# A change to a kernel

A Trainium2 kernel in Tile. Each change is traced through the code before it is run; then its result is given, and at the end why.

## The inputs

From the reference program:

~~~python
D_MODEL = 1024
BATCH = 1
SEQ = 2048
DEPTH = 2
PLE_DIM = 256
RET_HEADS = 4
RET_HEAD_DIM = 128
SB_HEADS = 4
SB_HEAD_DIM = 128
RET_WIDTH = RET_HEADS * RET_HEAD_DIM
SB_WIDTH = SB_HEADS * SB_HEAD_DIM
EVEN_WIDTH = RET_WIDTH + SB_WIDTH
EVEN_PROJ = 4 * RET_WIDTH + 4 * SB_WIDTH
RET_CHUNK = 128
SB_BLOCK = 128
ROPE_BASE = 10000.0
RWKV_HEAD_DIM = 64
RWKV_HEADS = D_MODEL // RWKV_HEAD_DIM
DECAY_LORA = 64
ICLR_LORA = 64
VRES_LORA = 32
N_EVEN = (DEPTH + 1) // 2
N_ODD = DEPTH // 2
N_VRES = max(N_ODD - 1, 0)
RMS_EPS = 1e-6
GN_EPS = 1e-5
LNX_EPS = 64e-5
kernel_name = "hybrid_retention_stickbreak_rwkv7_ple"
_drawn_inputs = setup_inputs
def setup_inputs(seed: int = 0) -> dict:
    key = jax.random.key(seed)
    ks = jax.random.split(key, 32)
    nrm = lambda kk, shape, s: jax.random.normal(kk, shape, jnp.float32) * s
    uni = lambda kk, shape: jax.random.uniform(kk, shape, jnp.float32)
    D = D_MODEL
    return {
        "x": nrm(ks[0], (BATCH, SEQ, D), 1.0),
        "p": nrm(ks[1], (DEPTH, BATCH, SEQ, PLE_DIM), 1.0),
        "norm_gain": 1.0 + nrm(ks[2], (DEPTH, D), 0.1),
        "final_gain": 1.0 + nrm(ks[3], (D,), 0.1),
        "ple_proj": nrm(ks[4], (DEPTH, PLE_DIM, D), PLE_DIM ** -0.5),
        "ple_gate": nrm(ks[5], (DEPTH, D, D), D ** -0.5),
        "even_w_in": nrm(ks[6], (N_EVEN, D, EVEN_PROJ), D ** -0.5),
        "even_w_out": nrm(ks[7], (N_EVEN, EVEN_WIDTH, D), EVEN_WIDTH ** -0.5),
        "ret_gn_gain": 1.0 + nrm(ks[8], (N_EVEN, RET_WIDTH), 0.1),
        "odd_mu": uni(ks[9], (N_ODD, 6, D)),
        "odd_w_in": nrm(ks[10], (N_ODD, 4, D, D), D ** -0.5),
        "odd_w_out": nrm(ks[11], (N_ODD, D, D), D ** -0.5),
        "rwkv_w0": -6.0 + 5.0 * uni(ks[12], (N_ODD, D)),
        "rwkv_w1": nrm(ks[13], (N_ODD, D, DECAY_LORA), D ** -0.5),
        "rwkv_w2": nrm(ks[14], (N_ODD, DECAY_LORA, D), 0.1 * DECAY_LORA ** -0.5),
        "rwkv_a0": nrm(ks[15], (N_ODD, D), 0.1),
        "rwkv_a1": nrm(ks[16], (N_ODD, D, ICLR_LORA), D ** -0.5),
        "rwkv_a2": nrm(ks[17], (N_ODD, ICLR_LORA, D), 0.1 * ICLR_LORA ** -0.5),
        "rwkv_v0": 1.0 + nrm(ks[18], (N_VRES, D), 0.1),
        "rwkv_v1": nrm(ks[19], (N_VRES, D, VRES_LORA), D ** -0.5),
        "rwkv_v2": nrm(ks[20], (N_VRES, VRES_LORA, D), 0.1 * VRES_LORA ** -0.5),
        "rwkv_k_k": 0.85 + nrm(ks[21], (N_ODD, D), 0.1),
        "rwkv_k_a": 1.0 + nrm(ks[22], (N_ODD, D), 0.1),
        "rwkv_r_k": nrm(ks[23], (N_ODD, RWKV_HEADS, RWKV_HEAD_DIM), 0.1),
        "rwkv_lnx_gain": 1.0 + nrm(ks[24], (N_ODD, D), 0.1),
        "rwkv_lnx_bias": nrm(ks[25], (N_ODD, D), 0.02),
    }
def setup_inputs(seed=0):
    import zlib
    import numpy as np
    out = dict(_drawn_inputs(seed))
    spreads = {}
    factors = {'rwkv_w1': 8.0,
     'rwkv_w2': 8.0,
     'rwkv_a0': 3.966,
     'rwkv_a1': 3.974,
     'rwkv_a2': 4.009,
     'rwkv_lnx_bias': 8.0}
    for name, (base, spread) in spreads.items():
        noise = np.random.default_rng([zlib.crc32(name.encode()), seed]).standard_normal(out[name].shape)
        drawn = base * np.exp(spread * noise) if base else spread * noise
        out[name] = __import__('jax').numpy.asarray(drawn.astype(out[name].dtype))
    for name, factor in factors.items():
        out[name] = (out[name] * factor).astype(out[name].dtype)
    return out
~~~

## The kernel

This version passes the check below. Parts that the changes do not touch are left out, as marked.

~~~python
import math
from contextlib import ExitStack
import numpy as np
import concourse.bass as bass
import concourse.tile as tile
from concourse import mybir
F32 = mybir.dt.float32
F32R = mybir.dt.float32r
BF16 = mybir.dt.bfloat16
I32 = mybir.dt.int32
AF = mybir.ActivationFunctionType
ALU = mybir.AluOpType
PSUM = bass.MemoryType.PSUM
DRAM = bass.MemoryType.DRAM
P = 128
D = 1024
S = 2048
NB = D // P
HT = 1024
NHALF = S // HT
TB = 512
NTB = HT // TB
NTT = HT // P
RH = 4
SH = 4
NH = 16
C = 64
PA = 5
PB = 3
PC = 20
PD = 5
LOAD = 2.0
ORDER = ["gggggqkvpqkvbqpvbqpvbqpbqpbbqb", "qbbbbbbbbbqpbqpkqpkqgqpgvqpgvgvgvg"]
COST = {"q": 1.4, "g": 0.9, "k": 0.45, "v": 0.7}
RATIO = 1.0
PRE = [2.0, 2.0, 4.0]
RATIO_B = 0.95
SIDE = 2
LEAD = {"v": 300, "b": 300}
LEADS = [2000, 2000]
PLE = 256
EARLY = 5
GATES = [["0", "1", "", "23"], ["0", "1", "23", ""]]
ATTN_STEPS = [1, 3]
GROUPS_OUT = [3, 3, 2]
GROUPS_PLE = [2, 2, 2, 2]
GROUPS_R = [2, 1, 1, 1, 1, 1, 1]
# ... lines 48 to 58 left out
C_LOW = 512
# ... lines 60 to 66 left out
V_G0, V_G1, V_GF, V_MU, V_W0, V_A0, V_KK, V_KA, V_RK, V_GN = 0, 1, 2, 3, 9, 10, 11, 12, 13, 14
V_N = 15
def constants():
    p = np.arange(P)
    c = np.zeros((P, C_N), np.float32)
    c[:, C_ID : C_ID + P] = np.eye(P)
    c[:, C_RET : C_RET + P] = p[:, None] <= p[None, :]
    c[:, C_SB : C_SB + P] = np.where(p[None, :] < p[:, None], 0.0, NEG)
    s, t = (p % C)[:, None], np.arange(C)[None, :]
    c[:, C_ST : C_ST + C] = s < t
    c[:, C_IN : C_IN + C] = s <= t
    c[:, C_LOW] = p % 32 >= 16
    c[:, C_SEL] = p < 64
    c[:, C_SEL + 1] = p >= 64
    g = 1.0 - 2.0 ** (-5.0 - np.arange(RH))
# ... lines 82 to 88 stand in the diff
    inv = (10000.0 ** (-np.arange(64) / 64)).astype(np.float32)
    ang = (np.arange(S, dtype=np.float32)[:, None] * inv[None, :]).astype(np.float64)
    rope = np.concatenate([np.cos(ang), -np.sin(ang), np.sin(ang)], 1).astype(np.float32)
    return c, rope, np.broadcast_to(np.eye(16, dtype=np.float32), (P, 16, 16))
def interleave(*gens):
    live = [[g, n] for g, n in gens]
    while live:
        for it in list(live):
            for _ in range(it[1]):
                try:
                    next(it[0])
                except StopIteration:
                    live.remove(it)
                    break
def merge(a, b, ratio, tc=None, ahead=0):
    live, t = [a, b], [0.0, 0.0]
    while any(live):
        n = 0 if live[0] and (not live[1] or t[0] <= t[1]) else 1
        try:
            if n and ahead:
                with tc.high_priority(offset=ahead):
                    c = next(live[n])
            else:
                c = next(live[n])
            t[n] += (c or 0.0) * (1.0, ratio)[n]
        except StopIteration:
            live[n] = None
class Trunk:
    def __init__(self, ctx, tc, ins, out):
# ... lines 118 to 128 left out
        nc.scalar.copy(self.identr, self.ident)
        self.sbmask = self.cst.tile([P, P], F32R, name="sbmask")
        nc.scalar.copy(self.sbmask, k[:, C_SB : C_SB + P])
# ... lines 132 to 135 left out
        self.ssacc = self.cst.tile([P, HT], F32, name="ssacc")
        self.gstate = self.dr.tile([P, RH, P], F32, name="gstate")
        self.sstate = self.dr.tile([P, NB, C], F32, name="sstate")
        self.pc = self.cst.tile([P, NB, HT // C], F32, name="pc")
        self.rs_kept = self.cst.tile([P, NHALF * NTT], F32, name="rs_kept")
        self.dd = {}
    def open_dense(self, es, beside=False, act="left"):
        pool = lambda name, bufs, **kw: es.enter_context(self.tc.tile_pool(name=name, bufs=bufs, **kw))
        side = {"side": "right"} if beside else {}
        self.wraw, wp = pool("wraw", 2, **side), pool("wp", 2 if beside else 5, **side)
# ... lines 146 to 150 left out
    def u(self, s):
        self.n += 1
        return f"{s}_{self.n}"
    def load_vectors(self):
# ... lines 155 to 168 left out
        v = self.cst.tile([P, n], F32, name="vec")
        with self.tc.tile_pool(name="vl", bufs=1) as vl, self.tc.tile_pool(name="vps", bufs=1, space=PSUM) as vps:
            t = vl.tile([n, P], F32, name="vrows")
            nc.gpsimd.memset(t, 0.0)
            for j, src in rows:
                nc.sync.dma_start(t[j * NB : j * NB + src.shape[0], :], src)
# ... lines 175 to 178 left out
        self.vec = v
        self.omu = self.cst.tile([P, 6 * NB], F32, name="omu")
        nc.vector.tensor_scalar(self.omu, v[:, V_MU * NB : (V_MU + 6) * NB], -1.0, 1.0, op0=ALU.mult, op1=ALU.add)
        self.oka = self.cst.tile([P, NB], F32, name="oka")
        nc.vector.tensor_scalar(self.oka, v[:, V_KA * NB : (V_KA + 1) * NB], -1.0, 1.0, op0=ALU.mult, op1=ALU.add)
    def col(self, which, b):
        return self.vec[:, which * NB + b : which * NB + b + 1]
    def split(self, src, hi, lo, lo_eng=None):
        nc = self.nc
        nc.scalar.copy(hi, src)
        (lo_eng or nc.vector).tensor_tensor(lo, src, hi.bitcast(F32), op=ALU.subtract)
    def weights(self, src, shape):
        nc = self.nc
        raw = self.wraw.tile(shape, F32, tag="wraw", name=self.u("wraw"))
        for dst, s in src(raw):
            nc.sync.dma_start(dst, s)
        wp = self.wps[0]
        self.wps = self.wps[1:] + [wp]
        hi = wp.tile(shape, F32R, tag="whi", name=self.u("whi"))
        lo = wp.tile(shape, F32R, tag="wlo", name=self.u("wlo"))
        self.split(raw, hi, lo, nc.gpsimd)
        return hi, lo
    def w_cols(self, w, c0, nb=NB, ncol=P):
        return self.weights(
            lambda raw: [(raw, w[:, c0 : c0 + ncol].rearrange("(b p) c -> p b c", p=P))], [P, nb, ncol]
        )
    def w_rows(self, w, b0, c0):
        return self.weights(
            lambda raw: [(raw, w[b0 * P : (b0 + 2) * P, c0 : c0 + 512].rearrange("(b p) c -> p b c", p=P))],
            [P, 2, 512],
        )
    def mm3(self, ps, a, b, first, last):
        nc = self.nc
        nc.tensor.matmul(ps, a[0], b[0], start=first, stop=False)
        nc.tensor.matmul(ps, a[0], b[1], start=False, stop=False)
        nc.tensor.matmul(ps, a[1], b[0], start=False, stop=last)
    def proj_T(self, w, acts, evac, psp, ts=range(NTB), t0=0):
        pss = {t: psp[t % len(psp)].tile([P, TB], F32, tag="proj", name=self.u("pj")) for t in ts}
        for d in range(NB):
            for t in ts:
                sl = slice((t - t0) * TB, (t - t0 + 1) * TB)
                self.mm3(
                    pss[t], (w[0][:, d, :], w[1][:, d, :]), (acts[d][0][:, sl], acts[d][1][:, sl]), d == 0, d == NB - 1
                )
            if d % 2 or len(ts) > 1:
                yield
        for t in ts:
            evac(t, pss[t])
        yield
    def proj_groups(self, sizes, load, acts, evacs, psp, ts=range(NTB)):
        ws, ob = {}, 0
        for n in sizes:
            obs = range(ob, ob + n)
            ob += n
            for k, t in enumerate(ts):
                for o in obs if k == 0 else range(ob, min(ob + 1, NB)):
                    if o not in ws:
                        ws[o] = load(o)
                for o in obs:
                    yield from self.proj_T(ws[o], acts, evacs(o), psp, ts=[t], t0=ts[0])
# ... lines 239 to 254 stand in the diff
                    )
                yield
            for j in range(2):
                evac(t0 + j, pss[j])
            yield
    def new_acts(self, nb=NB, n=HT):
        return [
            tuple(self.act.tile([P, n], F32R, tag="act", name=self.u("act")) for _ in range(2)) for _ in range(nb)
        ]
    def rsqrt(self, sb, src, scale, eps, n, tag):
        nc = self.nc
        v, y, h = [sb.tile([P, n], F32, tag=f"{tag}{j}", name=self.u(tag)) for j in range(3)]
        b = y.bitcast(I32)
        nc.vector.tensor_scalar(v, src, scale, eps, op0=ALU.mult, op1=ALU.add)
        nc.vector.tensor_scalar(h, src, -0.5 * scale, -0.5 * eps, op0=ALU.mult, op1=ALU.add)
        nc.vector.tensor_scalar(b, v.bitcast(I32), 1, None, op0=ALU.logical_shift_right)
        nc.vector.tensor_scalar(b, b, -1.0, float(0x5F3759DF), op0=ALU.mult, op1=ALU.add)
        for _ in range(3):
            nc.vector.tensor_tensor(v, y, y, op=ALU.mult)
            nc.vector.tensor_tensor(v, v, h, op=ALU.mult)
            nc.vector.scalar_tensor_tensor(y, v, 1.5, y, op0=ALU.add, op1=ALU.mult)
        return y
    def l0_norm(self, w):
        nc, tc = self.nc, self.tc
        self.hn = self.new_acts()
        self.xT = [self.dr.tile([P, HT], F32, name=self.u("xT")) for _ in range(NB)]
        with (
            tc.tile_pool(name="n0x", bufs=2, side="right") as sx,
            tc.tile_pool(name="n0", bufs=2, side="right") as sb,
            tc.tile_pool(name="n0p", bufs=1, space=PSUM, side="right") as psp,
        ):
            xs, st = [], sx.tile([P, NTT], F32, name="st", bufs=1)
            def load(t):
                xt = sx.tile([P, D], F32, tag="x", name=self.u("x"), bufs=NTT)
                r0 = w * HT + t * P
                nc.sync.dma_start(xt, self.i["x"][0, r0 : r0 + P, :])
                xs.append(xt)
            def stats(t):
                sq = sx.tile([P, D], BF16, tag="sq", name=self.u("sq"), bufs=1)
                nc.scalar.activation(sq, xs[t], AF.Square, accum_out=st[:, t : t + 1])
            def scales(tb):
                rs = self.rsqrt(sx, st[:, tb * 4 : tb * 4 + 4], 1.0 / D, RMS_EPS, 4, "rs")
                rbp = psp.tile([P, TB], F32, tag="rb", name=self.u("rbp"))
                for j in range(4):
                    nc.tensor.matmul(
                        rbp[:, j * P : (j + 1) * P],
                        rs[:, j : j + 1].to_broadcast([P, P]),
# ... lines 302 to 306 left out
                nc.scalar.copy(rb, rbp)
                return rb
            for t in range(4):
                load(t)
            if w == 0:
                vectors = self.load_vectors()
                next(vectors)
            for t in range(4):
                load(t + 4)
                stats(t)
            if w == 0:
                for _ in vectors:
                    pass
            for tb in range(NTB):
                rb = scales(tb)
                for d in range(NB):
                    if tb == 0 and d % 2:
                        stats(4 + d // 2)
                    xp = psp.tile([P, TB], F32, tag="xp", name=self.u("xp"), bufs=3)
                    for j in range(4):
                        nc.tensor.transpose(xp[:, j * P : (j + 1) * P], xs[tb * 4 + j][:, d * P : (d + 1) * P], self.ident)
# ... lines 328 to 334 left out
    def next_stats(self, w, sb, pt):
# ... lines 336 to 338 left out
        units, xs = [(t, q) for t in range(NTT) for q in range(2)], []
        def load(t, q):
            x = sb.tile([P, 4, P], F32, tag="nx", name=self.u("nx"))
            r0 = w * HT + t * P
            nc.sync.dma_start(x.rearrange("p a b -> p (a b)"), self.i["x"][0, r0 : r0 + P, q * TB : (q + 1) * TB])
            xs.append(x)
# ... lines 345 to 371 left out
    def l0_norm_next(self):
        nc, tc = self.nc, self.tc
        self.hn = self.new_acts()
        self.xT = [self.xnext[:, d] for d in range(NB)]
        with tc.tile_pool(name="n1", bufs=2, side="right") as sb:
# ... lines 377 to 385 left out
    def retention(self, w, pjs):
        nc, tc = self.nc, self.tc
        wi = self.i["even_w_in"][0]
        with ExitStack() as es:
            pool = lambda n, b, **kw: es.enter_context(tc.tile_pool(name=n, bufs=b, **kw))
            sb = pool("rt", 2)
            pj = [pjs] * 3 + [pool("rtj", 1, space=PSUM)]
# ... lines 393 to 401 left out
            def load(h):
                res = []
                for b0 in range(0, NB, 2):
                    res.append(
                        self.weights(
                            lambda raw: [
                                (
                                    raw[:, b, :].rearrange("p (s f) -> p s f", s=4),
                                    wi[(b0 + b) * P : (b0 + b + 1) * P, :].rearrange("p (s f) -> p s f", s=8)[
                                        :, 0:4, h * P : (h + 1) * P
                                    ],
                                )
                                for b in range(2)
                            ],
                            [P, 2, 512],
                        )
                    )
                return res
            def head(h, ws):
                on = sb.tile([P, NTT, P], F32, tag="on", name=self.u("on"))
                sg = sb.tile([P, NTT, P], F32, tag="sg", name=self.u("sg"))
# ... lines 423 to 453 left out
                    ob = po.tile([P, 2, P], F32, tag="ob", name=self.u("ob"))
# ... lines 455 to 491 left out
    def stick(self, w, pj):
        nc, tc, dd = self.nc, self.tc, self.dd
        wi = self.i["even_w_in"][0]
        with ExitStack() as es:
            pool = lambda n, b, **kw: es.enter_context(tc.tile_pool(name=n, bufs=b, **kw))
            sb = pool("sk", 2, side="right")
            def vproj():
                ws = [self.w_rows(wi, b0, 3072) for b0 in range(0, NB, 2)]
                dd["v", w] = self.dr.tile([2, P, NTT, 512], F32, name=self.u("dv"))
                def evac(t, ps):
                    vt = sb.tile([P, 2, 512], F32R, tag="pst", name=self.u("vt"))
                    self.split(ps, vt[:, 0], vt[:, 1])
                    for j in range(2):
                        nc.scalar.dma_start(dd["v", w][j, :, t], vt[:, j].bitcast(F32))
                yield from self.proj_N(ws, self.hn, evac, [pj])
            def proj(parts):
                for nm, h in parts:
                    c0 = {"k": 2560, "q": 2048, "g": 3584}[nm]
                    wt = self.w_cols(wi, c0 + h * P)
                    dd[nm, h, w] = self.dr.tile([1 if nm == "g" else 2, P, HT], F32, name=self.u("d" + nm))
                    def evac(t, ps):
                        dst = dd[nm, h, w]
                        sl = slice(t * TB, (t + 1) * TB)
                        st = sb.tile([P, 2, TB], F32R, tag="pst", name=self.u("pst"))
                        hi, lo = st[:, 0], st[:, 1]
                        if nm == "k":
                            self.split(ps, hi, lo)
                        elif nm == "q":
                            nc.scalar.activation(hi, ps, AF.Copy, scale=QK)
                            nc.vector.scalar_tensor_tensor(
                                lo, ps, QK, hi.bitcast(F32), op0=ALU.mult, op1=ALU.subtract
                            )
                        else:
                            nc.scalar.copy(hi.bitcast(F32), ps)
                        for j in range(dst.shape[0]):
                            nc.scalar.dma_start(dst[j, :, sl], st[:, j].bitcast(F32))
# ... lines 528 to 536 left out
    def attention(self, w, es):
# ... lines 538 to 540 left out
        sb = pool("at", 2)
# ... lines 542 to 545 left out
        def attn(h):
# ... lines 547 to 559 left out
            def unit(qp, g, st):
# ... lines 561 to 563 left out
                ts = slice(qp * 256, (qp + 1) * 256)
# ... lines 565 to 569 left out
                wt = []
# ... lines 571 to 580 left out
                    be = sb.tile([P, 512], F32, tag="be", name=self.u("be"), bufs=4)[:, :kw]
# ... lines 582 to 635 left out
    def tail(self, l, w, mixed, gates, resid, side=None, ts=range(NTB)):
        nc, tc, i = self.nc, self.tc, self.i
        w_out = i["even_w_out"][0] if l == 0 else i["odd_w_out"][0]
        with ExitStack() as es:
# ... lines 640 to 644 left out
            pj = pool("tlj", 3, space=PSUM, **end)
# ... lines 646 to 648 left out
            n, t0 = len(ts) * TB, ts[0] * TB
# ... lines 650 to 663 left out
            hs = [tuple(hp.tile([P, n], F32R, tag="hp", name=self.u("hp")) for _ in range(2)) for _ in range(NB)]
            def res_evac(ob):
                def evac(t, ps):
                    sl = slice(t * TB, (t + 1) * TB)
                    r = sb.tile([P, TB], F32, tag="r", name=self.u("r"))
                    nc.sync.dma_start(r, resid[ob][:, sl])
                    nc.vector.tensor_tensor(r, ps, r, op=ALU.add)
                    self.split(r, hs[ob][0][:, tok(t)], hs[ob][1][:, tok(t)], nc.gpsimd)
# ... lines 672 to 689 left out
            def load(ob):
                if l == 0:
                    h1.append(self.dr.tile([P, HT], F32, name=self.u("h1")))
                else:
                    h1.append(self.act.tile([P, n], F32, tag="act", name=self.u("h2")))
                wg = self.w_cols(i["ple_gate"][l], ob * P)
                wqs[ob] = self.w_cols(i["ple_proj"][l], ob * P, nb=2)
                return wg
            def ple_evac(ob):
                wq = wqs[ob]
                def evac(t, ps):
# ... lines 701 to 753 left out
    def finish(self, w, h, rs, tts, sb, pt):
        nc = self.nc
        def load(t, q):
            x = sb.tile([P, 4, P], F32, tag="fx", name=self.u("fx"), bufs=3)
            nc.sync.dma_start(x, h[:, 4 * q : 4 * q + 4, t * P : (t + 1) * P])
            return x
        units = [(t, q) for t in tts for q in range(2)]
        xs = [load(*units[0])]
# ... lines 762 to 774 left out
    def tail_lean(self, es, parts):
        nc, i = self.nc, self.i
        pool = lambda n, b, **kw: es.enter_context(self.tc.tile_pool(name=n, bufs=b, **kw))
        act, wp, self.wraw = [pool(n, b, side="right") for n, b in (("act", 8), ("wp", 2), ("wraw", 1))]
# ... lines 779 to 781 left out
        sb = pool("tl", 1)
        pj = pool("tlj", 2, space=PSUM, side="right")
        pp = pool("tlp", 1, space=PSUM, side="right")
        T = lambda tag, n=1: early.tile([P, TB], F32, tag=tag, name=self.u(tag), bufs=n)
        tok = lambda b: slice(b * TB, (b + 1) * TB)
        done = []
        def proj(wt, acts):
            ps = pj.tile([P, TB], F32, tag="proj", name=self.u("pj"))
# ... lines 790 to 805 left out
        def spread(staged):
            acts = []
# ... lines 808 to 812 left out
        def block(blk, staged, following):
# ... lines 814 to 816 left out
            wt = self.w_cols(w_out, 0)
# ... lines 818 to 820 left out
            for ob in range(NB):
                nwt = self.w_cols(w_out, (ob + 1) * P) if ob + 1 < NB else self.w_cols(i["ple_gate"][l], 0)
# ... lines 823 to 833 left out
                wt = nwt
# ... lines 835 to 846 left out
            hs = spread(staged)
            yield LOAD
            ahead = []
            for ob in range(NB):
                raw = sb.tile([P, 2, P], F32, tag="pwr", name=self.u("pw"))
                nc.sync.dma_start(raw, i["ple_proj"][l][:, ob * P : (ob + 1) * P].rearrange("(b p) c -> p b c", p=P))
                wq = [sb.tile([P, 2, P], F32R, tag=f"pw{j}", name=self.u("pw")) for j in range(2)]
                self.split(raw, wq[0], wq[1], nc.gpsimd)
                nwt = self.w_cols(i["ple_gate"][l], (ob + 1) * P) if ob + 1 < NB else None
# ... lines 856 to 861 left out
                wt = nwt
# ... lines 863 to 882 left out
        def keep(blk):
            w, t0 = blk[0][1], blk[1] * 4
# ... lines 885 to 887 left out
        def run():
            blocks = [(part, b) for part in parts for b in part[2]]
            staged, late = [gated(blocks[0], d, "go") for d in range(NB)], None
            for n, blk in enumerate(blocks):
                g = block(blk, staged, blocks[n + 1] if n + 1 < len(blocks) else None)
                k = 0
                while True:
                    try:
                        c = next(g)
                    except StopIteration as e:
                        staged = e.value
                        break
                    yield c
                    k += 1
                    if late and k == 12:
                        keep(late)
                        late = None
                if blk[0][0] == 1:
                    late = blk
            if late:
                yield
                keep(late)
        return run()
    def token_rstd(self, sb, psp, tag="pt", tts=range(NTT)):
        nc = self.nc
        ps = psp.tile([P, len(tts)], F32, tag=tag, name=self.u("ssp"))
# ... lines 914 to 916 left out
    def l1_proj(self, w, h1):
        nc, tc, i = self.nc, self.tc, self.i
        wi = i["odd_w_in"][0]
# ... lines 920 to 924 left out
        d_g = [dr([P, HT], "g") for _ in range(NB)]
        d_r = [dr([P, HT], "r") for _ in range(NB)]
        d_k = [dr([P, HT], "kk") for _ in range(NB)]
        with ExitStack() as es:
            pool = lambda n, b, **kw: es.enter_context(tc.tile_pool(name=n, bufs=b, **kw))
            if w:
                hnps = [pool("pjh", 7, side="right")] * 7 + [pool("pjk", 1)]
                act2 = pool("pja", 2, side="right")
                sb = pool("pj", 1)
                ev = pool("pje", 1)
            else:
                ev = pool("pje", 1)
                sb = pool("pj", 1)
                act2 = pool("pja", 2)
                hnps = [pool("pjh", 8)] * 8
            pj = [pool("pjj", 2, space=PSUM, side="right"), pool("pjl", 2, space=PSUM)]
            psn = pool("pjn", 1, space=PSUM, side="right")
            ps1 = pool("pj1", 1, space=PSUM)
# ... lines 943 to 950 left out
            nc.scalar.copy(hexp, hx0)
            def rows(ob, t):
                return slice(64 * (ob % 2) + 32 * t, 64 * (ob % 2) + 32 * t + 32)
            def head_sums(ps, ob, t, x):
                nc.tensor.matmul(ps[rows(ob, t)], hsum[:, ob // 2], x, start=ob < 2, stop=ob >= NB - 2)
            rs = self.token_rstd(ev, psn, "rnp")
            rb = [ev.tile([P, TB], F32, tag="L" if t else "sg", name=self.u("rb")) for t in range(NTB)]
            for t in range(NTB):
                rbp = pj[0].tile([P, TB], F32, tag="proj", name=self.u("rbp"))
                for j in range(4):
                    jj = t * 4 + j
                    nc.tensor.matmul(
                        rbp[:, j * P : (j + 1) * P],
                        rs[:, jj : jj + 1].to_broadcast([P, P]),
# ... lines 965 to 968 left out
                nc.scalar.copy(rb[t], rbp)
            hn = []
            def normed(d, t):
                if t == 0:
                    hn.append(hnps[d].tile([P, HT + 1], F32, tag="hn", name=self.u("hn")))
                h, last = hn[d], self.hnlast[:, d : d + 1]
                x = ev.tile([P, TB], F32, tag="ev", name=self.u("hx"), bufs=2)
                nc.sync.dma_start(x, h1[d][:, t * TB : (t + 1) * TB])
                if t == 0:
                    nc.vector.tensor_copy(h[:, 0:1], last)
                nc.vector.scalar_tensor_tensor(
                    h[:, 1 + t * TB : 1 + (t + 1) * TB], x, self.col(V_G1, d), rb[t], op0=ALU.mult, op1=ALU.mult
                )
                if t == NTB - 1:
                    nc.vector.tensor_copy(last, h[:, HT : HT + 1])
            turn = [0]
            def mix_half(p, d, t, x, spread, early=False):
                tag = ("mxa", "kb", "mxa", "ar")[turn[0] % 4] if p < 3 and not early else "mxa"
                a = (sb if tag != "mxa" else ev).tile(
                    [P, TB], F32, tag=tag, name=self.u("mxa"), bufs=2 if tag == "mxa" else 1
                )
                sl = slice(t * TB, (t + 1) * TB)
                src, scale = hn[d][:, 1 + t * TB : 1 + (t + 1) * TB], self.omu[:, p * NB + d : p * NB + d + 1]
                turn[0] += 1
                dve = spread and turn[0] % 3 == 0
                if dve:
                    nc.vector.tensor_scalar_mul(a, src, scale)
                else:
# ... lines 997 to 1027 stand in the diff
                def evac(t, ps):
                    e = ev.tile([P, TB], F32, tag="ev", name=self.u("ev"), bufs=2)
# ... lines 1030 to 1065 stand in the diff
                    nc.scalar.activation(m[0:64], pm[t][0:64], AF.Tanh)
                    nc.scalar.copy(m[64:128], pm[t][64:128])
                    self.split(m, mid[0][:, sl], mid[1][:, sl])
            ssp = pst.tile([P, TB], F32, tag="pt", name=self.u("ssk"))
            waiting = []
            def sums():
                while waiting:
                    head_sums(ssp, *waiting.pop(0))
            def k_evac(ob):
                put = to_dram(d_k[ob])
                def evac(t, ps):
                    if t == 0 and ob % 2 == 0:
                        sums()
                    put(t, ps)
                    sq = sb.tile([P, TB], F32, tag=("a", "r", "k", "r")[ob % 2 * 2 + t], name=self.u("sq"), bufs=(1, 2, 1, 2)[ob % 2 * 2 + t])
                    nc.scalar.activation(sq, ps, AF.Square, scale=self.col(V_KK, ob))
# ... lines 1082 to 1090 stand in the diff
                pl.tile([P, TB], F32, tag=tag, name=self.u("rn")) for pl, tag in ((ev, "sg"), (ev, "L"), (sb, "pw"))
            ]
            nc.vector.tensor_copy(ss, ssp)
            nc.scalar.activation(rn, ss, AF.Sqrt)
            nc.vector.tensor_scalar_max(rn, rn, 1e-12)
            nc.vector.reciprocal(rn, rn)
            nc.vector.tensor_tensor(tn, rn, rn, op=ALU.mult)
            nc.vector.tensor_tensor(tn, tn, ss, op=ALU.mult)
# ... lines 1099 to 1108 stand in the diff
                        e = ev.tile([P, TB], F32, tag="ev", name=self.u("ev"), bufs=2)
                        nc.scalar.copy(e, ps)
                        for par in range(2):
                            nc.sync.dma_start(
                                self.d_v[par, t * P : (t + 1) * P, nh * 256 : (nh + 1) * 256].rearrange(
                                    "t (o f) -> t o f", f=C
                                ),
                                e.rearrange("p (o s f) -> p s o f", s=2, f=C)[:, par],
# ... lines 1117 to 1123 stand in the diff
                    lambda raw: [(raw[0:64, :], i["rwkv_w2"][0]), (raw[64:128, :], i["rwkv_a2"][0])], [P, D]
                )
                w0h = sb.tile([P, 2 * NB], F32, tag="w0h", name=self.u("w0h"))
                nc.vector.tensor_scalar_mul(w0h, self.vec[:, V_W0 * NB : (V_W0 + 2) * NB], 0.5)
                NC = TB // C
                late = []
                for ob in range(NB):
                    for t in range(NTB):
                        sl = slice(t * TB, (t + 1) * TB)
                        T = lambda tag, **kw: (ev if tag in ("sg", "L") else sb).tile(
                            [P, TB], F32, tag=tag, name=self.u(tag), **kw
                        )
                        cs = lambda x: x.rearrange("p (c t) -> p c t", t=C)
                        r, k = T("r", bufs=2), T("k")
                        nc.sync.dma_start(r, d_r[ob][:, sl])
                        nc.sync.dma_start(k, d_k[ob][:, sl])
# ... lines 1140 to 1164 stand in the diff
                            L, scan, sg, 0.0, op0=ALU.mult, op1=ALU.add
                        )
                        pw = sb.tile([P, NC, C + 1], F32, tag="pw", name=self.u("pw"))
                        nc.gpsimd.memset(pw[:, :, 0:1], 1.0)
                        nc.scalar.activation(pw[:, :, 1 : C + 1], cs(L), AF.Exp, scale=-DEC)
                        nc.gpsimd.tensor_copy(self.pc[:, ob, t * NC : (t + 1) * NC], pw[:, :, C])
                        en = T("sg")
                        nc.scalar.activation(en, L, AF.Exp, scale=DEC)
                        yield
                        kp = ev.tile([P, TB], F32, tag="mxa", name=self.u("kp"), bufs=2)
                        nc.vector.tensor_scalar(
                            kp, a, self.col(V_KA, ob), self.oka[:, ob : ob + 1], op0=ALU.mult, op1=ALU.add
                        )
                        nc.gpsimd.tensor_tensor(kp, kp, k, op=ALU.mult)
                        nc.vector.scalar_tensor_tensor(k, k, self.col(V_KK, ob), rnp, op0=ALU.mult, op1=ALU.mult)
# ... lines 1180 to 1182 left out
                        nc.vector.tensor_tensor(ar[:, :, 0], cs(k), pw[:, :, 0:C], op=ALU.mult)
                        nc.gpsimd.tensor_tensor(ar[:, :, 1], cs(r), pw[:, :, 1 : C + 1], op=ALU.mult)
                        nc.vector.scalar_tensor_tensor(r, kp, self.col(V_RK, ob), r, op0=ALU.mult, op1=ALU.mult)
                        late.append((ob, t, r))
                        nc.vector.tensor_tensor(a, a, k, op=ALU.mult)
                        for par in range(2):
                            hs = slice(64 * par, 64 * par + 64)
                            nc.vector.tensor_tensor(kb[hs, :, par], cs(a)[hs], cs(en)[hs], op=ALU.mult)
                            nc.gpsimd.tensor_tensor(kb[hs, :, 1 - par], cs(kp)[hs], cs(en)[hs], op=ALU.mult)
# ... lines 1192 to 1197 left out
                nc.scalar.copy(bs, bnp)
                yield
                yield
                btp = psn.tile([P, 4, P], F32, tag="rnp", name=self.u("btp"))
                for j in range(4):
                    nc.tensor.transpose(btp[:, j], bs[:, j * P : (j + 1) * P], self.ident)
                bon = ev.tile([P, 2, NTT, NB], F32, tag="bon", name=self.u("bon"))
                for t in range(NTB):
                    for par in range(2):
                        src = btp.rearrange("p j (ol t oh s) -> p t s j oh ol", ol=2, t=2, s=2)[:, t, par, :, 0 : NB // 2]
                        dst = bon[:, par, 4 * t : 4 * t + 4].rearrange("p j (oh ol) -> p j oh ol", ol=2)
                        nc.vector.tensor_copy(dst, src)
                for par in range(2):
                    nc.scalar.dma_start(self.d_b[par].rearrange("(t p) o -> p t o", p=P), bon[:, par])
            def dense():
                yield from v_proj()
                yield from g_proj()
            interleave((dense(), PA), (prep(), PB))
        return d_g
    def recur(self, w, es, lean=False, early=0):
        nc, tc, i = self.nc, self.tc, self.i
        yT = self.dr.tile([P, NB, HT], F32, name=self.u("yT"))
        pool = lambda n, b, **kw: es.enter_context(tc.tile_pool(name=n, bufs=b, **kw))
        sb = pool("rc", 2)
# ... lines 1222 to 1225 left out
        pg, pg2, pt, px, py = [psum[n] for n in ("rcg", "rch", "rct", "rcx", "rcy")]
# ... lines 1227 to 1229 left out
        half = lambda par: slice(64 * par, 64 * par + 64)
        NCH = HT // C
        st = [{} for _ in range(NCH)]
        T = lambda tag, shape, bufs: sb.tile(shape, F32, tag=tag, name=self.u(tag), bufs=bufs)
        TF = lambda tag, shape, bufs: fin.tile(shape, F32, tag=tag, name=self.u(tag), bufs=bufs)
        lnx = []
        for nm in ("rwkv_lnx_gain", "rwkv_lnx_bias"):
# ... lines 1237 to 1242 left out
        def load(s):
            d = st[s]
            d["xr"] = T("xr", [P, 2, NB, 2, C], ahead + 1)
            for par in range(2):
                nc.sync.dma_start(d["xr"][half(par), par], self.d_ar[half(par), :, s])
            d["kb"] = T("kb", [P, NB, 2, C], ahead)
            nc.sync.dma_start(d["kb"], self.d_kb[:, :, s])
        def load_v(s):
            d = st[s]
            d["w"] = T("w", [P, 2, 2, NB, C], 2)
            for par in range(2):
                src = self.d_v[par, s * C : (s + 1) * C, :].rearrange("t (o f) -> t o f", f=C)
                for j in range(2):
                    nc.sync.dma_start(d["w"][half(1 - par), j, par], src)
        def gram(s):
# ... lines 1258 to 1265 left out
            for g in range(2):
                obs = slice(4 * g, 4 * g + 4)
                for par in range(2):
# ... lines 1269 to 1274 left out
                    bc = lambda m: m.unsqueeze(1).to_broadcast([64, 4, m.shape[1]])
# ... lines 1276 to 1281 left out
        def base(p):
# ... lines 1283 to 1288 left out
            wb = T("wb", [P, 16, 16], 1)
# ... lines 1290 to 1366 left out
        def heads(ps, lhs, rhs):
            for ob in range(NB):
                for par in range(2):
                    hs = half(par)
# ... lines 1371 to 1381 left out
        def chunk(s):
# ... lines 1383 to 1390 left out
            xs = T("xs", [P, NB, C], 1)
# ... lines 1392 to 1409 left out
            for par in range(2):
                hs = half(par)
# ... lines 1412 to 1420 left out
            for ob in range(NB):
# ... lines 1422 to 1424 left out
                for par in range(2):
                    o, hs = ps[half(par), ob], half(par)
# ... lines 1427 to 1435 left out
        def post(s):
            d = st[s]
            y, vt = d["y"], d["vt"]
            bc = lambda x: x.unsqueeze(2).to_broadcast([P, NB, C])
# ... lines 1440 to 1534 left out
    def run(self):
# ... lines 1536 to 1538 left out
        for w in range(NHALF):
            sb_gate = lambda d, sl: None if d < RH else self.dd["g", d - RH, w][0, :, sl]
            with ExitStack() as es:
# ... lines 1542 to 1544 left out
                with self.tc.tile_pool(name="skj", bufs=3, space=PSUM) as pj:
# ... lines 1546 to 1588 left out
    live = []
    for g in gens:
        for _ in range(n):
# ... lines 1592 to 1598 left out
        for _ in g:
# ... lines 1600 to 1641 left out
~~~

## The check

Each version is built for the chip and then run in the instruction-level simulator with its race detector on. The run must end, and the outputs must be finite and agree with the reference within bounds. A version can fail by a data race, a semaphore race, a deadlock, NaN or inf, wrong values, a read of memory that it has not written, or a refusal by the build. The simulator fills memory that was never written with NaN and refuses most reads of bytes that still belong to an earlier tile. Tile gives a tile its slot at its first write; tiles of one tag take their slots in the order in which the code first writes them, while other ready work may be reordered; a deadlock over slots is found when the kernel is built.

## Change 1, to the kernel above

~~~diff
--- before.py
+++ after.py
@@ -82,7 +82,7 @@
     c[:, C_QS : C_QS + RH] = g[None, :] ** (p - (P - 1.0))[:, None]
     c[:, C_KS : C_KS + RH] = QK * g[None, :] ** (P - 1.0 - p)[:, None]
     row, ch = np.arange(32)[None, None, :], np.arange(P)[:, None, None]
-    hs = (row == 2 * np.arange(4)[None, :, None] + ch // 64).astype(np.float32)
+    hs = (row % 16 == 2 * np.arange(4)[None, :, None] + ch // 64).astype(np.float32)
     c[:, C_HS : C_HS + P] = hs.reshape(P, P)
     c[:, C_HX : C_HX + 4 * P] = np.tile(hs.transpose(2, 1, 0).reshape(32, 4 * P), (4, 1))
     c[:, C_SCAN : C_SCAN + TB] = (np.arange(TB) % C != 0)[None, :]
@@ -239,16 +239,43 @@
                     if k == len(ts) - 1:
                         del ws[o]
                         yield o
+    def proj_pairs(self, load, acts, evacs, psp):
+        nxt = [load(0), load(1)]
+        for o0 in range(0, NB, 2):
+            ws = nxt
+            nxt = []
+            pss = [[psp[t].tile([P, TB], F32, tag="proj", name=self.u("pj")) for t in range(NTB)] for _ in range(2)]
+            for ts in [[t] for t in range(NTB)] if o0 == 0 else [range(NTB)]:
+                for d in range(NB):
+                    if len(nxt) < 2 and o0 + 2 < NB and d in (1, 5):
+                        nxt.append(load(o0 + 2 + len(nxt)))
+                    for o in range(2):
+                        for t in ts:
+                            self.mm3(pss[o][t], (ws[o][0][:, d, :], ws[o][1][:, d, :]), acts[d][t], d == 0, d == NB - 1)
+                        if len(ts) > 1 or o:
+                            yield
+                if o0 == 0:
+                    for o in range(2):
+                        evacs(o0 + o)(ts[0], pss[o][ts[0]])
+            if o0:
+                for o in range(2):
+                    evac = evacs(o0 + o)
+                    for t in range(NTB):
+                        evac(t, pss[o][t])
+                    yield
     def proj_N(self, ws, acts, evac, psp):
         for t0 in range(0, NTT, 2):
             pss = [psp[(t0 + j) % len(psp)].tile([P, TB], F32, tag="proj", name=self.u("pj")) for j in range(2)]
             for d in range(NB):
                 for j in range(2):
-                    sl = slice((t0 + j) * P, (t0 + j + 1) * P)
+                    a, t = acts[d], t0 + j
+                    if isinstance(a[0], tuple):
+                        a, t = a[t // 4], t % 4
+                    sl = slice(t * P, (t + 1) * P)
                     hi, lo = ws[d // 2]
                     self.mm3(
                         pss[j],
-                        (acts[d][0][:, sl], acts[d][1][:, sl]),
+                        (a[0][:, sl], a[1][:, sl]),
                         (hi[:, d % 2, :], lo[:, d % 2, :]),
                         d == 0,
                         d == NB - 1,
@@ -997,31 +1024,21 @@
                     nc.scalar.activation(a, src, AF.Copy, scale=scale)
                 yield
                 nc.vector.scalar_tensor_tensor(a, hn[d][:, sl], self.col(V_MU + p, d), a, op0=ALU.mult, op1=ALU.add)
-                self.split(a, x[0][:, sl], x[1][:, sl], nc.vector if dve else nc.gpsimd)
+                self.split(a, x[0], x[1], nc.vector if dve else nc.gpsimd)
                 yield
-            def new_mix(src):
-                return tuple(src.tile([P, HT], F32R, tag="act", name=self.u("xs")) for _ in range(2))
-            def mix_tile(p, d, src):
-                x = new_mix(src)
+            def mix(p, norm=False):
+                xs, live = [[] for _ in range(NB)], None
                 for t in range(NTB):
-                    for _ in mix_half(p, d, t, x, True):
-                        pass
-                return x
-            def mix(p, first=8, norm=False):
-                xs, live = [], None
-                order = [(d, t) for d in range(NB) for t in range(NTB)]
-                if norm:
-                    order.sort(key=lambda x: x[1])
-                for d, t in order:
-                    if norm:
-                        normed(d, t)
-                    if t == 0:
-                        xs.append(new_mix(act2 if d == first else self.act))
-                    g = mix_half(p, d, t, xs[d], not norm, norm and (w > 0 or (d, t) == (0, 0)))
-                    next(g)
-                    if live:
-                        next(live)
-                    live = g
+                    for d in range(NB):
+                        if norm:
+                            normed(d, t)
+                        x = self.act.tile([P, HT], F32R, tag="act", name=self.u("xs"))
+                        xs[d].append((x[:, 0:TB], x[:, TB:HT]))
+                        g = mix_half(p, d, t, xs[d][t], not norm, norm and (w > 0 or (d, t) == (0, 0)))
+                        next(g)
+                        if live:
+                            next(live)
+                        live = g
                 next(live)
                 return xs
             def to_dram(dst):
@@ -1030,36 +1047,46 @@
                     nc.scalar.copy(e, ps)
                     nc.scalar.dma_start(dst[:, t * TB : (t + 1) * TB], e)
                 return evac
-            def run(p, evacs, xs):
-                wt = self.w_cols(wi[p], 0)
-                for ob in range(NB):
-                    nwt = self.w_cols(wi[p], (ob + 1) * P) if ob + 1 < NB else None
-                    yield from self.proj_T(wt, xs, evacs(ob), pj)
-                    wt = nwt
-            mid = [sb.tile([P, HT], F32R, tag=f"mid{j}", name=self.u("mid")) for j in range(2)]
+            def load(p):
+                return lambda ob: self.w_cols(wi[p], ob * P)
+            mid = []
             def lora():
                 pm = [ps1.tile([P, TB], F32, tag=f"lora{t}", name=self.u("pm")) for t in range(NTB)]
-                for _ in range(PC):
-                    yield
-                for which, (p, nm) in enumerate(((4, "rwkv_w1"), (5, "rwkv_a1"))):
-                    def src(raw):
-                        nc.gpsimd.memset(raw, 0.0)
-                        return [(raw[:, :, which * 64 : which * 64 + 64], i[nm][0].rearrange("(b p) c -> p b c", p=P))]
-                    w1 = self.weights(src, [P, NB, P])
+                raw, sh = [self.wraw.tile([P, NB, P], F32, tag="wraw", name=self.u("w1")) for _ in range(2)]
+                for j, nm in enumerate(("rwkv_w1", "rwkv_a1")):
+                    nc.sync.dma_start(raw[:, :, j * 64 : j * 64 + 64], i[nm][0].rearrange("(b p) c -> p b c", p=P))
+                wa = [sb.tile([P, NB, P], F32R, tag=f"mid{j}", name=self.u("wa")) for j in range(2)]
+                wb = [
+                    [sb.tile([P, NB // 2, P], F32R, tag=tg, name=self.u("wb"), bufs=n) for tg, n in pair]
+                    for pair in ((("r", 2), ("r", 2)), (("k", 1), ("a", 1)))
+                ]
+                for j in range(2):
+                    hs = slice(64 * j, 64 * j + 64)
+                    bc = lambda x, c: x[:, c * NB : (c + 1) * NB].unsqueeze(2).to_broadcast([P, NB, 64])
+                    mu = self.vec[:, V_MU * NB : (V_MU + 6) * NB]
+                    nc.vector.tensor_tensor(sh[:, :, hs], raw[:, :, hs], bc(mu, 4 + j), op=ALU.mult)
+                    nc.vector.tensor_tensor(raw[:, :, hs], raw[:, :, hs], bc(self.omu, 4 + j), op=ALU.mult)
+                self.split(raw, wa[0], wa[1], nc.gpsimd)
+                for q in range(2):
+                    self.split(sh[:, 4 * q : 4 * q + 4], wb[0][q], wb[1][q], nc.gpsimd)
+                yield
+                for t in range(NTB):
                     for d in range(NB):
-                        x = mix_tile(p, d, act2)
+                        x = act2.tile([P, 2, TB + 1], F32R, tag="act", name=self.u("hs"))
+                        self.split(
+                            hn[d][:, t * TB : t * TB + TB + 1], x[:, 0], x[:, 1], nc.gpsimd if d % 2 else nc.vector
+                        )
                         for _ in range(PD):
                             yield
-                        for t in range(NTB):
-                            sl = slice(t * TB, (t + 1) * TB)
-                            self.mm3(
-                                pm[t],
-                                (w1[0][:, d], w1[1][:, d]),
-                                (x[0][:, sl], x[1][:, sl]),
-                                which == 0 and d == 0,
-                                which == 1 and d == NB - 1,
-                            )
+                        self.mm3(
+                            pm[t], (wa[0][:, d], wa[1][:, d]), (x[:, 0, 1:], x[:, 1, 1:]), d == 0, False
+                        )
+                        q, e = divmod(d, 4)
+                        self.mm3(
+                            pm[t], (wb[0][q][:, e], wb[1][q][:, e]), (x[:, 0, 0:TB], x[:, 1, 0:TB]), False, d == NB - 1
+                        )
                         yield
+                mid.extend(sb.tile([P, HT], F32R, tag=f"mid{j}", name=self.u("mid")) for j in range(2))
                 for t in range(NTB):
                     sl = slice(t * TB, (t + 1) * TB)
                     m = ev.tile([P, TB], F32, tag="ev", name=self.u("mm"), bufs=2)
@@ -1082,9 +1109,8 @@
                     waiting.append((ob, t, sq))
                 return evac
             def rk_proj():
-                load = lambda ob: self.w_cols(wi[0], ob * P)
-                yield from self.proj_groups(GROUPS_R, load, mix(0, norm=True), lambda ob: to_dram(d_r[ob]), pj)
-                yield from run(1, k_evac, mix(1))
+                yield from self.proj_pairs(load(0), mix(0, norm=True), lambda ob: to_dram(d_r[ob]), pj)
+                yield from self.proj_pairs(load(1), mix(1), k_evac, pj)
             interleave((rk_proj(), 1), (lora(), 1))
             sums()
             ss, rn, tn = [
@@ -1099,10 +1125,14 @@
             nc.vector.tensor_scalar(tn, tn, -0.5, 1.5, op0=ALU.mult, op1=ALU.add)
             nc.vector.tensor_tensor(rn, rn, tn, op=ALU.mult)
             nc.vector.tensor_scalar_min(rn, rn, 1e12)
-            rnh, rnl = [sb.tile([P, TB], F32R, tag=f"rn{j}", name=self.u("rns")) for j in range(2)]
-            self.split(rn, rnh, rnl)
+            rnc = sb.tile([P, TB], F32R, tag="rn0", name=self.u("rns"))
+            low = self.k[:, C_LOW : C_LOW + 1]
+            rnh = ev.tile([P, TB], F32R, tag="L", name=self.u("rnh"))
+            nc.scalar.copy(rnh, rn)
+            nc.vector.scalar_tensor_tensor(rnc, rnh.bitcast(F32), low, rn, op0=ALU.mult, op1=ALU.subtract)
+            nc.vector.tensor_tensor(rnc, rn, rnc.bitcast(F32), op=ALU.add)
             def v_proj():
-                xs = mix(2, 0)
+                xs = mix(2)
                 for nh in range(2):
                     ws = [self.w_rows(wi[2], b0, nh * 512) for b0 in range(0, NB, 2)]
                     def evac(t, ps):
@@ -1117,7 +1147,7 @@
                             )
                     yield from self.proj_N(ws, xs, evac, pj)
             def g_proj():
-                yield from run(3, lambda ob: to_dram(d_g[ob]), mix(3, 1))
+                yield from self.proj_pairs(load(3), mix(3), lambda ob: to_dram(d_g[ob]), pj)
             bnp = pst.tile([P, TB], F32, tag="pt", name=self.u("bnp"))
             def prep():
                 w2 = self.weights(
@@ -1140,25 +1170,23 @@
                         yield
                         while t == 0 and late:
                             head_sums(bnp, *late.pop(0))
-                        lora = []
+                        lora, oc = [], slice(ob * P, (ob + 1) * P)
+                        pss = [ps1.tile([P, TB], F32, tag=f"lora{j}", name=self.u("lora")) for j in range(2)]
+                        for n, (jw, jm) in enumerate(((0, 0), (0, 1), (1, 0))):
+                            for j in range(2):
+                                hs = slice(64 * j, 64 * j + 64)
+                                nc.tensor.matmul(pss[j], w2[jw][hs, oc], mid[jm][hs, sl], start=n == 0, stop=n == 2)
                         for j, tag in ((0, "sg"), (1, "a")):
-                            hs = slice(64 * j, 64 * j + 64)
-                            oc = slice(ob * P, (ob + 1) * P)
-                            ps = ps1.tile([P, TB], F32, tag=f"lora{j}", name=self.u("lora"))
-                            self.mm3(
-                                ps, (w2[0][hs, oc], w2[1][hs, oc]), (mid[0][hs, sl], mid[1][hs, sl]), True, True
-                            )
                             x = T(tag)
                             nc.scalar.activation(
-                                x, ps, AF.Tanh, scale=0.5, bias=w0h[:, j * NB + ob : j * NB + ob + 1]
+                                x, pss[j], AF.Tanh, scale=0.5, bias=w0h[:, j * NB + ob : j * NB + ob + 1]
                             )
                             nc.vector.tensor_scalar(x, x, 0.5, 0.5, op0=ALU.mult, op1=ALU.add)
                             lora.append(x)
                         sg, a = lora
                         rnp = psn.tile([P, TB], F32, tag="rnp", name=self.u("rnp"))
                         hs, x = rows(ob, t), hexp[rows(ob, t), ob // 2]
-                        nc.tensor.matmul(rnp, x, rnh[hs], start=True, stop=False)
-                        nc.tensor.matmul(rnp, x, rnl[hs], start=False, stop=True)
+                        nc.tensor.matmul(rnp, x, rnc[hs], start=True, stop=True)
                         yield
                         L = T("L")
                         nc.vector.tensor_tensor_scan(
~~~

### Trace

1. The diff, in order.
- `constants()`: `hs` gets `row % 16`, so columns C_HS and C_HX change in value but not in shape.
- `proj_pairs` is new: two output blocks by two `t` halves, four PSUM tiles of tag "proj", and weights loaded a pair ahead.
- `proj_N` also accepts `acts[d]` as a list of per-`t` pairs.
- `mix_half` writes `x[0], x[1]`. `mix` packs the hi and lo of one half into one `[P, HT]` "act" tile, always in `self.act`.
- `lora` scales the weights instead of the activations. It takes two "wraw" tiles, "mid0"/"mid1" for `wa`, "r","r","k","a" for `wb`, and `[P,2,513]` tiles in `act2`.
- `rk_proj`, `v_proj` and `g_proj` move to the new forms.
- `rnh, rnl` in "rn0"/"rn1" become `rnc` in "rn0" and `rnh` in `ev` tag "L".
- `prep`: the two lora products are interleaved, and one `rnp` matmul replaces two.

2. `hs` and its users. `2*np.arange(4) + ch//64` lies in 0..7, so rows 0..7 and now 16..23 of each 32-row group are one. `head_sums` therefore puts each head's sum on rows r and r+16. For the bonus, `src` splits 128 columns as `(ol t oh s)` with `oh` = 128/8 = 16 and keeps `0 : NB // 2`, which is rows 0..7 only. The duplicates are ignored there.

3. Does the single `rnp` matmul rebuild hi + lo? `low` is `p % 32 >= 16`.
- On rows 0..15 the first operation writes 0·rnh − rn into an F32R tile, that is −round(rn). The second writes rn − round(rn), the low part.
- On rows 16..31 it writes rnh − rn, then rn + (rnh − rn) = rnh.
- `hexp` adds rows r and r+16, giving rnh plus the remainder. Rows 8..15 and 24..31 meet zeros in `hexp` and hold finite values clamped by 1e12.
The arithmetic closes.

4. `proj_pairs` slots. `pj` has pools "pjj" and "pjl", two buffers each. `pss` takes `psp[t]` for o = 0, 1: two tiles from each pool. At o0 = 0, t = 0, the two "pjj" tiles get eight `mm3` each with first at d = 0 and last at d = 7, then are evacuated; t = 1 does the same in "pjl". At o0 = 2 and after, all four are open, each in its own bank. Weights: `load(2)` at d = 1 and `load(3)` at d = 5 of the first t pass; in the second pass `len(nxt) < 2` is false. At o0 = 6 nothing is loaded, since 8 < 8 is false. Indices close.

5. `k_evac` order at o0 = 0 is (0,0),(1,0),(0,1),(1,1). Their `rows` start at 0, 64, 32, 96: four quadrants, each with `start=ob < 2`. Per the Trainium skill's page "PSUM — Partial Sum Buffer", a first matmul clears only the quadrants it writes, so the changed order loses nothing. `sq` tags are a, k, r, r, with buffers 1, 1, 2, 2, read by `sums()` before (2,0) takes "a" again.

6. Do `wb` and `sq` lock each other over "r", "k" and "a"? `rk_proj` yields 16 times at o0 = 0 and 3·18 = 54 times after, 70 in all, so `k_evac(0)` at t = 0 is traced in next number 79. `lora` yields once, then 16·6 = 96 times; its last matmul on `wb` is traced in next number 97. So `sq` in "a" is requested before the last read of `wb[1][1]` is traced. That read needs `hn`, an `act2` tile and `pm[1]`; none comes from `sq` or from the k PSUM tiles. The "ev" tile for `m` (next 98) follows the `e` tiles of the first four evacuations, which need only `ps` and their DMA. `sq` can wait without a ring. No cycle here.

7. `lora` operands. `raw` is filled by two DMAs on columns 0:64 and 64:128, and `sh` is fully written by two DVE multiplies before its split. `hn[d][:, 0:513]` covers the previous token plus 512, and at t = 1 columns 512:1025 end at HT + 1. `x[:, 0, 1:]` is the current token against `omu`-scaled weights and `x[:, 0, 0:TB]` the previous one against `mu`, matching `mix_half`. `mid` takes "mid0"/"mid1" after every read of `wa` is traced, and its writes depend on `pm`, which needs all those reads anyway. That closes.

8. `mix` and `proj_N`. Sixteen "act" tiles of `[P, HT]` are made per mix, as many as eight pairs before. `acts[d]` is a list whose element 0 is a tuple, so `isinstance(a[0], tuple)` picks `a[t // 4]` and `t % 4`: t = 5 gives half 1, columns 128:256. For `self.hn`, `a[0]` is a tile and the old path stays. In `proj_pairs`, `acts[d][t]` is (hi, lo). Correct.

9. `prep` matmuls. `w2[jw][hs, oc]` and `mid[jm][hs, sl]` share partitions 0..63 or 64..127. The two row tiles write tags "lora0" and "lora1", separate PSUM tiles, so separate banks; the row-tile collision warned of on the PSUM page does not arise. The three products are hi·hi, hi·lo, lo·hi, with start at n = 0 and stop at n = 2.

10. The tile `rnh`. The context reads `ss, rn, tn = [ pl.tile([P, TB], F32, tag=tag, ...) for pl, tag in ((ev, "sg"), (ev, "L"), (sb, "pw")) ]`. So `rn` is the `ev` tile of tag "L", with no `bufs` override. Both branches open `ev = pool("pje", 1)`: one slot. The new line is `rnh = ev.tile([P, TB], F32R, tag="L", ...)`, again without `bufs`. Can `rnh` get a slot?
- Slot 0 of "L" went to `rb[1]`, then to `rn` at its `Sqrt`.
- `rnh` is first written by `nc.scalar.copy(rnh, rn)`. That write needs the slot `rn` holds.
- `rn` is released only after all its readers, and the copy is itself a reader. Two later lines read `rn` as well: `nc.vector.scalar_tensor_tensor(rnc, rnh.bitcast(F32), low, rn, ...)` and `nc.vector.tensor_tensor(rnc, rn, rnc.bitcast(F32), ...)`. The first also needs `rnh`.
The copy waits for a release that waits for the copy. No reordering breaks this.

11. Could a different binding save it? `ss` maps to "sg", `rn` to "L", `tn` to "pw" by list position, and `rn` is not rebound between the list and the copy in the printed lines (`reciprocal`, the `tn` steps, the `min` at 1e12 all write in place). The displaced version used "rn0" and "rn1" in `sb`, away from `rn`. The cycle stands in both w = 0 and w = 1.

12. Space: `act2` tiles grow from 4096 to 4104 bytes before padding, twice, while "rn1" (2048 bytes) goes. The growth is small and no fault follows from it.

13. Weighing. The head-sum duplication, the pair projection, the folded lora weights and the shared "r/k/a" tags all hold in the printed code. One fault is certain on every schedule: `rnh` and its source `rn` need the single "L" slot of `pje` at once. Slots are assigned at build, so the forecast is a slot deadlock found there, before any value is computed.

Verdict before the run: it deadlocks (chance of passing: 3 in 100).

### Result

The version deadlocked.

~~~text
DeadlockException: Deadlock detected!
Tile k_1666_8438 (needed by I-8440, InstDMACopy from kernel.py::1169) is waiting for a slot of tag 'k' of pool 'pj' (bufs=1); all of that tag's slots are held by k_1649_8360.
Tile r_1682_8545 (needed by I-8547, InstDMACopy from kernel.py::1168) is waiting for a slot of tag 'r' of pool 'pj' (bufs=2); all of that tag's slots are held by r_1648_8359, r_1665_8437.
Tile pw_1673_8489 (needed by I-8490, InstMemset from kernel.py::1196) is waiting for a slot of tag 'pw' of pool 'pj' (bufs=1); all of that tag's slots are held by pw_1656_8381.
Tile rnh_1596_8193 (needed by I-8194, InstTensorCopy from kernel.py::1131) is waiting for a slot of tag 'L' of pool 'pje' (bufs=1); all of that tag's slots are held by rn_1593_8181.
Tile a_1670_8482 (needed by I-8483, InstActivation from kernel.py::1181) is waiting for a slot of tag 'a' of pool 'pj' (bufs=1); all of that tag's slots are held by a_1653_8374.
Tile lora_1684_8551 (needed by I-8553, InstMatmult from kernel.py::1178) is waiting for a slot of tag 'lora0' of pool 'pj1' (bufs=1); all of that tag's slots are held by lora_1667_8471.
Tile lora_1685_8552 (needed by I-8554, InstMatmult from kernel.py::1178) is waiting for a slot of tag 'lora1' of pool 'pj1' (bufs=1); all of that tag's slots are held by lora_1668_8472.
Tile wraw_1926_9755 (needed by I-9756, InstDMACopy from kernel.py::194) is waiting for a slot of tag 'wraw' of pool 'wraw' (bufs=2); all of that tag's slots are held by wraw_1887_9545, wraw_1899_9631.
Tile whi_1888_9547 (needed by I-9549, InstTensorCopy from kernel.py::188) is waiting for a slot of tag 'whi' of pool 'wp' (bufs=5); all of that tag's slots are held by whi_1645_8353, whi_1834_9293, whi_1837_9299, whi_1844_9315, whi_1853_9369.
If the tiles on a line above must be live at the same time, raise bufs= for their tag or give some of them another tag.
  line 1666, in kernel: with tile.TileContext(nc, schedule_with_timeline_sim=True) as tc:
~~~

## Trying a fix

Step 10 found this: `rnh_1596_8193` waits for the single slot of tag "L" in `pje`, held by its source `rn_1593_8181`. A repair can give `rnh` another slot; "sg" is free, because `ss` is last read before the copy.

~~~diff
--- before.py
+++ after.py
@@ -1128,5 +1128,5 @@
             rnc = sb.tile([P, TB], F32R, tag="rn0", name=self.u("rns"))
             low = self.k[:, C_LOW : C_LOW + 1]
-            rnh = ev.tile([P, TB], F32R, tag="L", name=self.u("rnh"))
+            rnh = ev.tile([P, TB], F32R, tag="sg", name=self.u("rnh"))
             nc.scalar.copy(rnh, rn)
             nc.vector.scalar_tensor_tensor(rnc, rnh.bitcast(F32), low, rn, op0=ALU.mult, op1=ALU.subtract)
~~~

The copy now waits only for readers of `ss`, the last being the multiply of `tn` by `ss`; `rn` keeps "L" through both later reads. The first "sg" tile of `prep` waits for `rnh`, whose last reader needs nothing from `prep`. The tile has the tag's size, so no space is added. The other waits look downstream of `rnh`; a fault in left-out lines or in the larger `act2` tiles remains the main risk. Chance of passing: 87 in 100.

The patched version passed the check.

The pass confirms that the slot cycle is gone and that the values agree; the patched version was not run on a chip. The patch cures the fault and keeps the whole change. It adds a wait: the first "sg" tile of `prep` waits for the last reader of `rnh`. The forecast's "waits only for readers of `ss`" is false: the copy also waits for `nc.vector.tensor_scalar_min(rn, rn, 1e12)`, which writes its input.

## Why change 1 failed

Two tiles live at once cannot share a tag with one slot: by the slot rule under "The check", a tile takes its slot at its first write, and here that write reads the tile holding the slot. Before the change, `rnh` and `rnl` had the tags "rn0" and "rn1" of `sb`, so neither asked for the slot of `rn`.

On a chip. The build stops while the instructions are being ordered, so no program exists and nothing reaches a chip.

The trace in hindsight. The forecast of the trace was right, and steps 10 and 11 decided it: the single slot, and no rebinding of `rn`. Step 7 errs in one reason: the first write of `mid` depends on `pm[0]` alone, which does not need the reads of `wa` for `pm[1]`; that write waits for those reads because `wa` holds the slots of "mid0" and "mid1". Recounted: 16 + 3·18 = 70 yields, `k_evac(0)` in next 79, the last `wb` matmul in next 97, and 2·513·4 = 4104 bytes.

The doubts of steps 2 to 9 concern code that the patched version keeps as it was, with `PD` at 5. Its pass therefore covers the order that step 6 examined, the arithmetic of step 3 and the space of step 12. The failed build already bore on step 6: `rn` held its slot, and its first write depends through `ss` and `ssp` on every `sq`, so the `sq` tiles had got theirs. It said nothing of the values; the passing run does.

To carry over. When a change moves a temporary to another pool tag, list which tile holds each slot of that tag and its last reader. If every slot is held by a tile that the new tile's first write, or something that needs that write, still has to use, the build deadlocks.
